# A change to a kernel

A Trainium2 kernel in Tile. Each change is traced through the code before it is run; then its result is given, and at the end why.

## The inputs

From the reference program:

~~~python
D_MODEL = 2048
BATCH = 1
SEQ = 256
DEPTH = 1
DEC_BATCH = 1
DEC_SEQ = 32
PAST_LEN = 256
CHUNK = 64
Q_BLOCK = 128
HEAD_DIM = 128
SELF_WIDTH = 1536
DIFF_HEADS = SELF_WIDTH // (2 * HEAD_DIM)
DIFF_VDIM = 2 * HEAD_DIM
SB_HEADS = SELF_WIDTH // HEAD_DIM
MEM_HEADS = 4
MEM_WIDTH = MEM_HEADS * HEAD_DIM
MIX_WIDTH = SELF_WIDTH + MEM_WIDTH
N_MEM = 256
IN_WIDTH = 3 * SELF_WIDTH + MEM_WIDTH
N_BUCKETS = 32
MAX_DISTANCE = 128
PEER_HEADS = 8
PEER_QDIM = 256
N_KEYS = 128
N_EXPERTS = N_KEYS * N_KEYS
PEER_TOPK = 16
PEER_BLOCK = 256
N_MIXERS = 2
N_DIFF = (DEPTH + 1) // 2
ALPHA = (2 * DEPTH) ** 0.25
BETA = (8 * DEPTH) ** -0.25
LN_EPS = 1e-5
kernel_name = "hybrid_diffattn_stickbreak_peer_stream_step"
_drawn_inputs = setup_inputs
def setup_inputs(seed: int = 0) -> dict:
    key = jax.random.key(seed)
    ks = jax.random.split(key, 20)
    def nrm(k, shape, scale):
        return jax.random.normal(k, shape, jnp.float32) * scale
    return {
        "x_prompt": nrm(ks[0], (BATCH, SEQ, D_MODEL), 1.0),
        "x_sample": nrm(ks[1], (DEC_BATCH, DEC_SEQ, D_MODEL), 1.0),
        "cache_self_k": nrm(ks[2], (DEPTH, DEC_BATCH, PAST_LEN, SELF_WIDTH), 1.0),
        "cache_self_v": nrm(ks[3], (DEPTH, DEC_BATCH, PAST_LEN, SELF_WIDTH), 1.0),
        "cache_mem_k": nrm(ks[4], (DEPTH, DEC_BATCH, N_MEM, MEM_HEADS, HEAD_DIM), 1.0),
        "cache_mem_v": nrm(ks[5], (DEPTH, DEC_BATCH, N_MEM, MEM_HEADS, HEAD_DIM), 1.0),
        "mem_prompt": nrm(ks[6], (BATCH, N_MEM, D_MODEL), 1.0),
        "w_in": nrm(ks[7], (DEPTH, D_MODEL, IN_WIDTH), D_MODEL ** -0.5),
        "w_o": nrm(ks[8], (DEPTH, MIX_WIDTH, D_MODEL), BETA * MIX_WIDTH ** -0.5),
        "w_mem_k": nrm(ks[9], (DEPTH, D_MODEL, MEM_WIDTH), D_MODEL ** -0.5),
        "w_mem_v": nrm(ks[10], (DEPTH, D_MODEL, MEM_WIDTH), D_MODEL ** -0.5),
        "rel_bias_table": nrm(ks[11], (N_BUCKETS, DIFF_HEADS), 0.5),
        "diff_lambda": nrm(ks[12], (N_DIFF, 4, HEAD_DIM), 0.1),
        "diff_subln_g": 1.0 + nrm(ks[13], (N_DIFF, DIFF_VDIM), 0.02),
        "ln_g": 1.0 + nrm(ks[14], (DEPTH, 2, D_MODEL), 0.02),
        "ln_b": nrm(ks[15], (DEPTH, 2, D_MODEL), 0.02),
        "peer_w_q": nrm(ks[16], (DEPTH, D_MODEL, PEER_HEADS * PEER_QDIM), D_MODEL ** -0.5),
        "peer_sub_keys": nrm(ks[17], (DEPTH, PEER_HEADS, 2, N_KEYS, PEER_QDIM // 2), (PEER_QDIM // 2) ** -0.5),
        "peer_u": nrm(ks[18], (DEPTH, N_EXPERTS, D_MODEL), D_MODEL ** -0.5),
        "peer_v": nrm(ks[19], (DEPTH, N_EXPERTS, D_MODEL), BETA * PEER_HEADS ** -0.5),
    }
def setup_inputs(seed=0):
    import zlib
    import numpy as np
    out = dict(_drawn_inputs(seed))
    spreads = {}
    factors = {'diff_subln_g': 5.358, 'cache_mem_k': 4.225, 'cache_mem_v': 3.358}
    for name, (base, spread) in spreads.items():
        noise = np.random.default_rng([zlib.crc32(name.encode()), seed]).standard_normal(out[name].shape)
        drawn = base * np.exp(spread * noise) if base else spread * noise
        out[name] = __import__('jax').numpy.asarray(drawn.astype(out[name].dtype))
    for name, factor in factors.items():
        out[name] = (out[name] * factor).astype(out[name].dtype)
    return out
~~~

## The kernel

This version passes the check below. Parts that the changes do not touch are left out, as marked.

~~~python
from collections import deque
from contextlib import ExitStack
import concourse.bass as bass
import concourse.tile as tile
from concourse import mybir
from concourse._compat import with_exitstack
from concourse.masks import make_identity
F32 = mybir.dt.float32
F32R = mybir.dt.float32r
I32 = mybir.dt.int32
U32 = mybir.dt.uint32
AF = mybir.ActivationFunctionType
OP = mybir.AluOpType
AX = mybir.AxisListType
P = 128
D = 2048
DT = 16
NTOK = 288
ND = 224
NPROMPT = 256
NNEW = 32
SW = 1536
HEADS = 6
MEMH = 4
ALPHA = 2.0 ** 0.25
EPS = 1e-5
SCALE = 128.0 ** -0.5
LAM_INIT = 0.8 - 0.6
NEG = -1.0e30
NREL = 416
K = 16
NKEY = 128
SPLIT = 96
AHEAD = 2
RAW = 3
G0 = 64
GFIRST = 40
VEND = 226
URATE = 0.38
@with_exitstack
def tile_stream_step(ctx: ExitStack, tc, xT_d, xn_d, memT_d, ckT_d, cv_d, cmkT_d, cmv_d,
                     win_d, wo_d, wmk_d, wmv_d, rel_d, hot_d, lam_d, sub_d, lncol_d, lnrow_d,
                     wq_d, keys_d, ut_d, u_d, v_d,
                     y_o, kT_o, v_o, mkT_o, mv_o, dbg=None, stop=None):
    nc = tc.nc
    dbg = dbg or {}
    def dump(name, src):
        if name in dbg:
            nc.gpsimd.dma_start(dbg[name], src)
    const = ctx.enter_context(tc.tile_pool(name="const", bufs=1))
    strm = ctx.enter_context(tc.tile_pool(name="strm", bufs=3))
    psA = ctx.enter_context(tc.tile_pool(name="psA", bufs=4, space=bass.MemoryType.PSUM))
    psB = ctx.enter_context(tc.tile_pool(name="psB", bufs=4, space=bass.MemoryType.PSUM))
    dram = ctx.enter_context(tc.tile_pool(name="dram", bufs=1, space=bass.MemoryType.DRAM))
    ctx.enter_context(tc.manual_schedule())
    bank = [0]
    def num():
        bank[0] += 1
        return bank[0]
    def pa():
        return psA.tile([P, 512], F32, tag="a", name=f"pa{num()}")
    def pb():
        return psB.tile([P, 512], F32, tag="b", name=f"pb{num()}")
    def split_to(hi, lo, raw):
        nc.scalar.copy(hi, raw)
        nc.vector.tensor_sub(lo, raw, hi.bitcast(F32))
    keep = ctx.enter_context(tc.tile_pool(name="keep", bufs=1))
    x1g = keep.tile([P, D], F32, tag="x1g", name="x1g")
    e1T = keep.tile([P, ND], F32, tag="e1T", name="e1T")
    e2T = keep.tile([P, ND], F32, tag="e2T", name="e2T")
    gT = keep.tile([P, ND], F32, tag="gT", name="gT")
    ne1T = keep.tile([P, ND], F32, tag="ne1T", name="ne1T")
    ngT = keep.tile([P, ND], F32, tag="ngT", name="ngT")
    gidx = keep.tile([P, 2, 64], I32, tag="gidx", name="gidx")
    ggate = keep.tile([P, 64], F32, tag="ggate", name="ggate")
    gact = keep.tile([P, 2, 64], F32, tag="gact", name="gact")
    x1T_s = dram.tile([DT, P, ND], F32, tag="x1Ts", name="x1Ts")
    oTs = ExitStack()
    oTp = oTs.enter_context(tc.tile_pool(name="oTp", bufs=1, side="right"))
    oTh = oTp.tile([P, DT, NTOK], F32R, tag="oTh", name="oTh")
    oTl = oTp.tile([P, DT, NTOK], F32R, tag="oTl", name="oTl")
    xs = ExitStack()
    xp = xs.enter_context(tc.tile_pool(name="xp", bufs=1))
    xh = xp.tile([P, DT, NTOK], F32R, tag="xh", name="xh")
    xl = xp.tile([P, DT, NTOK], F32R, tag="xl", name="xl")
    mkT = xp.tile([P, MEMH, NPROMPT], F32, tag="mkT", name="mkT")
    mv = xp.tile([P, 2, 512], F32, tag="mv", name="mv")
    ms = ExitStack()
    memp = ms.enter_context(tc.tile_pool(name="memp", bufs=1, side="right"))
    memh = memp.tile([P, DT, NPROMPT], F32R, tag="memh", name="memh")
    meml = memp.tile([P, DT, NPROMPT], F32R, tag="meml", name="meml")
    def flat(t, a, b):
        return t[:, a:b].rearrange("p a b -> p (a b)")
    def mem_chunk(c):
        a, b = 4 * c, 4 * c + 4
        return flat(memT_d, a, b), 1024, flat(memh, a, b), flat(meml, a, b)
    def x_chunk(c):
        a, b = 3 * c, min(3 * c + 3, DT)
        return flat(xT_d, a, b), (b - a) * NTOK, flat(xh, a, b), flat(xl, a, b)
    def weight(src):
        return src, 1024, None, None
    M = [mem_chunk(c) for c in range(4)]
    X = [x_chunk(c) for c in range(6)]
    MK = [weight(wmk_d[h, half]) for h in range(MEMH) for half in range(2)]
    MV = [weight(wmv_d[u]) for u in range(8)]
# ... lines 106 to 111 left out
        A1_TILES += [("k", h, c, 12 + 2 * h + c) for c in range(2)]
        if 1 <= h <= MEMH:
            A1_TILES.append(("m", h - 1, 0, 35 + h))
    plan += [weight(win_d[t, half]) for *_, t in A1_TILES for half in range(2)]
    plan += [weight(wo_d[c, half]) for half in range(2) for c in range(4)]
    plan += [weight(wo_d[c, half]) for c in range(4, DT) for half in range(2)]
    Q_TILES = [2 * (pr + 4 * r) + c for pr in range(4) for r in range(2) for c in range(2)]
    plan += [weight(wq_d[t, half]) for half in range(2) for t in Q_TILES[:2]]
    plan += [weight(wq_d[t, half]) for t in Q_TILES[2:] for half in range(2)]
    plan += [weight(ut_d[i, half]) for i in range(NKEY) for half in range(2)]
    plan += [weight(v_d[i * P:(i + 1) * P, half * 1024:(half + 1) * 1024]) for half in range(2) for i in range(NKEY)]
    loaded, parts = {}, {}
    at = {"load": 0, "split": 0, "take": 0}
    def stream(n, ahead=AHEAD):
        while at["split"] <= min(n + ahead, len(plan) - 1):
            k = at["split"]
            while at["load"] <= min(k, len(plan) - 1):
                load_next()
            src, cols, hi, lo = plan[k]
            if hi is None:
                hi = strm.tile([P, 1024], F32R, tag="hi", name=f"hi{k}")
                lo = strm.tile([P, 1024], F32R, tag="lo", name=f"lo{k}")
                parts[k] = (hi, lo)
            split_to(hi, lo, loaded.pop(k)[:, :cols])
            at["split"] += 1
        while at["load"] <= min(n + RAW, len(plan) - 1):
            load_next()
    def load_next():
        k = at["load"]
        src, cols, _, _ = plan[k]
        raw = strm.tile([P, 1024], F32, tag="raw", name=f"raw{k}")
        nc.sync.dma_start(raw[:, :cols], src)
        loaded[k] = raw
        at["load"] += 1
    def take(ahead=AHEAD):
        while plan[at["take"]][2] is not None:
            at["take"] += 1
        n = at["take"]
        at["take"] += 1
        stream(n, ahead)
        return parts.pop(n)
    stages = []
    slow = deque()
    pace = {"rate": 0.0, "left": 0.0}
    def tick():
        for g in list(stages):
            try:
                next(g)
            except StopIteration:
                stages.remove(g)
        pace["left"] = min(pace["left"] + pace["rate"], 2.0 * pace["rate"])
        while pace["left"] > 0 and slow:
            try:
                pace["left"] -= next(slow[0])
            except StopIteration:
                slow.popleft()
    def drain(gen):
        for _ in gen:
            pass
    def mm_unit(ps, half, mh, ml, n, ticks=(3, 7)):
        hi, lo = take()
        for k in range(8):
            d = half * 8 + k
            wh, wl = hi[:, k * P:(k + 1) * P], lo[:, k * P:(k + 1) * P]
            nc.tensor.matmul(ps[:, :n], wh, mh[:, d, :n], start=(d == 0), stop=False)
            nc.tensor.matmul(ps[:, :n], wh, ml[:, d, :n], start=False, stop=False)
            nc.tensor.matmul(ps[:, :n], wl, mh[:, d, :n], start=False, stop=(d == DT - 1))
            if k in ticks:
                tick()
    def proj(mh, ml, n):
        ps = pa()
        for half in range(2):
            mm_unit(ps, half, mh, ml, n)
        return ps
    def rsqrt(pool, out, v, n, rows=P):
        t = pool.tile([P, 3, n], F32, tag=f"rs{n}", name=f"rs{num()}")[:rows]
        nc.vector.tensor_scalar(t[:, 0], v, EPS, None, op0=OP.add)
        nc.scalar.activation(t[:, 1], t[:, 0], AF.Sqrt)
        nc.vector.reciprocal(t[:, 1], t[:, 1])
        nc.vector.tensor_mul(t[:, 2], t[:, 1], t[:, 1])
        nc.vector.tensor_mul(t[:, 2], t[:, 2], t[:, 0])
        nc.vector.tensor_scalar(t[:, 2], t[:, 2], -0.5, 1.5, op0=OP.mult, op1=OP.add)
        nc.vector.tensor_mul(out, t[:, 1], t[:, 2])
    stream(-1)
    ident = const.tile([P, P], F32, tag="ident", name="ident")
    make_identity(nc, ident)
    identr = const.tile([P, P], F32R, tag="identr", name="identr")
    nc.vector.tensor_copy(identr, ident)
    iota = const.tile([P, NKEY], F32, tag="iota", name="iota")
    nc.gpsimd.iota(iota, pattern=[[1, NKEY]], base=0, channel_multiplier=0,
                   allow_small_or_imprecise_dtypes=True)
    lncol = const.tile([P, 2, DT], F32, tag="lncol", name="lncol")
    nc.gpsimd.dma_start(lncol, lncol_d)
    hot = memp.tile([32, NREL], F32, tag="hot", name="hot")
    nc.gpsimd.dma_start(hot, hot_d)
    rel = memp.tile([32, HEADS], F32, tag="rel", name="rel")
    nc.gpsimd.dma_start(rel, rel_d)
    relb = memp.tile([32, HEADS, P], F32, tag="relb", name="relb")
    bvec = memp.tile([P, HEADS, NREL], F32, tag="bvec", name="bvec")
    W = HEADS * NREL
    bias_s = dram.tile([P, W], F32, tag="bias", name="bias_s")
    def bias_job():
        nc.vector.tensor_copy(relb, rel.unsqueeze(2).to_broadcast([32, HEADS, P]))
        yield
        for h in range(HEADS):
            ps = pb()
            nc.tensor.matmul(ps[:, :NREL], relb[:, h], hot, start=True, stop=True)
            yield
            nc.scalar.copy(bvec[:, h], ps[:, :NREL])
        nc.gpsimd.dma_start(bias_s, bvec.rearrange("p a b -> p (a b)"))
# ... lines 222 to 229 left out
        hi, lo = take()
# ... lines 231 to 239 left out
    for t in range(2):
        nc.scalar.copy(mv[:, t], pv[t])
    nc.gpsimd.dma_start(mv_o.rearrange("(t p) c -> p t c", p=P), mv)
    while stages:
        tick()
    ms.close()
    ats = ExitStack()
    att = ats.enter_context(tc.tile_pool(name="att", bufs=1, side="right"))
    wk = ats.enter_context(tc.tile_pool(name="wk", bufs=2, side="right"))
    b0 = att.tile([P, HEADS, P], F32, tag="b0", name="b0")
    b1 = att.tile([P, HEADS, 2 * P], F32, tag="b1", name="b1")
    bS = att.tile([NNEW, HEADS, NTOK], F32, tag="bS", name="bS")
    bs = bias_s[:]
    def diag(off, rows, n):
        return bass.AP(tensor=bs.tensor, offset=bs.offset + off, ap=[[W - 1, rows], [NREL, HEADS], [1, n]])
    nc.gpsimd.dma_start(b0, diag(288, P, P))
    nc.gpsimd.dma_start(b1, diag(160, P, 2 * P))
    nc.gpsimd.dma_start(bS, diag(32, NNEW, NTOK))
    lamv = att.tile([P, 4, P], F32, tag="lamv", name="lamv")
    nc.gpsimd.dma_start(lamv, lam_d.unsqueeze(0).to_broadcast([P, 4, P]))
    subg = att.tile([P, 2 * P], F32, tag="subg", name="subg")
    nc.gpsimd.dma_start(subg, sub_d.to_broadcast([P, 2 * P]))
    cmk = att.tile([P, MEMH, 256], F32, tag="cmk", name="cmk")
    nc.gpsimd.dma_start(cmk, cmkT_d)
    cmv = att.tile([P, 2, 512], F32, tag="cmv", name="cmv")
    nc.gpsimd.dma_start(cmv, cmv_d)
    lams = att.tile([P, 4], F32, tag="lams", name="lams")
    lamt = att.tile([P, P], F32, tag="lamt", name="lamt")
    neglam = lams[:, 3:4]
    def setup_job():
        nc.vector.memset(b0[0:64, :, 64:128], NEG)
        nc.vector.memset(b1[0:64, :, 192:256], NEG)
        yield
        for j in range(2):
            nc.vector.scalar_tensor_tensor(lamt, lamv[:, 2 * j], 1.0, lamv[:, 2 * j + 1], op0=OP.mult, op1=OP.mult,
                                           accum_out=lams[:, j:j + 1])
        yield
        nc.scalar.activation(lams[:, 0:2], lams[:, 0:2], AF.Exp)
        yield
        nc.vector.tensor_sub(lams[:, 2:3], lams[:, 1:2], lams[:, 0:1])
        nc.vector.tensor_scalar(neglam, lams[:, 2:3], -LAM_INIT, None, op0=OP.add)
    def out_T(ps, kt):
        split_to(oTh[:, kt], oTl[:, kt], ps[:, :NTOK])
    def diff_attend(h, qT, kT, vT, ck, cv):
        vn = wk.tile([P, 2, 256], F32, tag="vn", name=f"vn{h}", bufs=1)
        vs = wk.tile([NNEW, 256], F32, tag="vs", name=f"vs{h}", bufs=1)
        tv, ts = pb(), pb()
        for t in range(2):
            for c in range(2):
                nc.tensor.transpose(tv[:, (2 * t + c) * P:(2 * t + c + 1) * P], vT[:, c, t * P:(t + 1) * P], ident)
        for c in range(2):
            nc.tensor.transpose(ts[:NNEW, c * P:(c + 1) * P], vT[:, c, NPROMPT:NTOK], ident)
        yield
        nc.scalar.copy(vn.rearrange("p a b -> p (a b)"), tv)
        nc.scalar.copy(vs, ts[:NNEW, :256])
        nc.gpsimd.dma_start(v_o[0:NPROMPT, h * 256:(h + 1) * 256].rearrange("(t p) c -> p t c", p=P), vn)
        nc.gpsimd.dma_start(v_o[NPROMPT:NTOK, h * 256:(h + 1) * 256], vs)
        TT = ((0, P, P, b0), (P, P, 2 * P, b1), (NPROMPT, NNEW, NTOK, bS))
        L = [wk.tile([P, 2, nk], F32, tag=f"L{t}", name=f"L{h}_{t}", bufs=1)[:rows]
             for t, (_, rows, nk, _) in enumerate(TT)]
        st = [wk.tile([P, 12], F32, tag=f"st{t}", name=f"st{h}_{t}")[:rows] for t, (_, rows, _, _) in enumerate(TT)]
# ... lines 301 to 307 left out
        for t in range(2):
            nk, bt = TT[t][2:]
            nc.vector.scalar_tensor_tensor(L[t], pl[t][:, :2 * nk].rearrange("p (c k) -> p c k", c=2), SCALE,
                                           bt[:, h].unsqueeze(1).to_broadcast([P, 2, nk]), op0=OP.mult, op1=OP.add)
        ps = [pb(), pb()]
        for c in range(2):
# ... lines 314 to 319 left out
        for t in range(2):
            nc.vector.tensor_reduce(out=st[t][:, 0:2], in_=L[t], op=OP.max, axis=AX.X)
            nc.vector.tensor_scalar(st[t][:, 2:4], st[t][:, 0:2], -1.0, None, op0=OP.mult)
        yield
        nc.vector.tensor_reduce(out=st[2][:, 0:2], in_=L[2], op=OP.max, axis=AX.X)
        nc.vector.tensor_scalar(st[2][:, 2:4], st[2][:, 0:2], -1.0, None, op0=OP.mult)
        def expo(t):
            for c in range(2):
                nc.scalar.activation(L[t][:, c], L[t][:, c], AF.Exp, bias=st[t][:, 2 + c:3 + c],
                                     accum_out=st[t][:, 4 + c:5 + c])
        w = [wk.tile([P, nk], F32, tag=f"w{t}", name=f"w{h}_{t}", bufs=1)[:rows]
             for t, (_, rows, nk, _) in enumerate(TT)]
        def weights(t):
            rows = TT[t][1]
            nc.vector.reciprocal(st[t][:, 6:8], st[t][:, 4:6])
            nc.vector.scalar_tensor_tensor(st[t][:, 8:9], st[t][:, 7:8], neglam[:rows], st[t][:, 4:5],
                                           op0=OP.mult, op1=OP.mult)
            nc.vector.scalar_tensor_tensor(w[t], L[t][:, 1], st[t][:, 8:9], L[t][:, 0], op0=OP.mult, op1=OP.add)
# ... lines 338 to 345 left out
        wT = [wk.tile([P, nb, rows], F32, tag=f"wT{t}", name=f"wT{h}_{t}", bufs=1)
# ... lines 347 to 368 left out
        o = [wk.tile([P, 256], F32, tag=f"o{t}", name=f"o{h}_{t}", bufs=1)[:rows] for t, (_, rows, _, _) in enumerate(TT)]
        sq = wk.tile([P, 256], F32, tag="sq", name=f"sq{h}", bufs=1)
        ss = wk.tile([P, 2, 3], F32, tag="ss", name=f"ss{h}")
# ... lines 372 to 382 left out
        rsqrt(wk, ss[:, 1], ss[:, 0], 3)
        nc.vector.tensor_scalar(ss[:, 1], ss[:, 1], 1.0 - LAM_INIT, None, op0=OP.mult)
        yield
        yield
# ... lines 387 to 398 left out
    def mem_attend(h, mq):
        TT = ((0, P, mkT[:, h]), (P, P, mkT[:, h]), (NPROMPT, NNEW, cmk[:, h]))
# ... lines 401 to 404 left out
        st = [wk.tile([P, 4], F32, tag=f"ms{t}", name=f"ms{h}_{t}")[:rows] for t, (_, rows, _) in enumerate(TT)]
        p = [wk.tile([P, 256], F32, tag=f"o{t}", name=f"mp{h}_{t}", bufs=1)[:rows] for t, (_, rows, _) in enumerate(TT)]
        yield
        for t in range(3):
            nc.vector.tensor_reduce(out=st[t][:, 0:1], in_=pl[t], op=OP.max, axis=AX.X)
            nc.vector.tensor_scalar(st[t][:, 1:2], st[t][:, 0:1], -SCALE, None, op0=OP.mult)
        yield
        for t in range(3):
            nc.scalar.activation(p[t], pl[t], AF.Exp, bias=st[t][:, 1:2], scale=SCALE, accum_out=st[t][:, 2:3])
        yield
        for t in range(3):
            nc.vector.reciprocal(st[t][:, 3:4], st[t][:, 2:3])
            nc.vector.tensor_scalar(p[t], p[t], st[t][:, 3:4], None, op0=OP.mult)
        yield
        tp = [pb(), pb()]
# ... lines 420 to 425 left out
        pT = wk.tile([P, 2, NTOK], F32, tag="pT", name=f"pT{h}", bufs=1)
# ... lines 427 to 440 left out
    def attend_chain():
        while True:
            while attends:
                busy.append(1)
                yield from attends.popleft()
                busy.pop()
                yield
            yield
    chain = attend_chain()
    stages.append(chain)
    T = {}
    for nm, h, c, _ in A1_TILES:
        if nm == "v" and c == 0:
            T = {}
            ck = wk.tile([P, 2, 256], F32, tag="ck", name=f"ck{h}")
            nc.gpsimd.dma_start(ck, ckT_d[:, h])
            cv = wk.tile([P, 2, 256], F32, tag="cv", name=f"cv{h}")
            nc.gpsimd.dma_start(cv, cv_d[:, :, h * 256:(h + 1) * 256])
        ps = proj(xh, xl, NTOK)
        if nm == "m":
            mq = wk.tile([P, NTOK], F32, tag="mq", name=f"mq{h}")
# ... lines 462 to 464 left out
        if c == 0:
            T[nm] = wk.tile([P, 2, NTOK], F32, tag=nm + "T", name=f"{nm}T{h}")
# ... lines 467 to 471 left out
    for c in range(4):
        mm_unit(pw[c], 0, oTh, oTl, NTOK, ticks=(1, 3, 5, 7))
    while attends or busy:
        tick()
    stages.remove(chain)
# ... lines 477 to 479 left out
    if stop == "A1":
        oTs.close()
        return
    x1s = ExitStack()
    x1p = x1s.enter_context(tc.tile_pool(name="x1p", bufs=1))
    x1h = x1p.tile([P, DT, NTOK], F32R, tag="x1h", name="x1h")
    x1l = x1p.tile([P, DT, NTOK], F32R, tag="x1l", name="x1l")
    qp = x1s.enter_context(tc.tile_pool(name="qp", bufs=2))
    keys = qp.tile([P, 16, NKEY], F32, tag="keys", name="keys", bufs=1)
    ns = ExitStack()
    nat = ns.enter_context(tc.tile_pool(name="nat", bufs=1))
    nwk = ns.enter_context(tc.tile_pool(name="nwk", bufs=3))
    xn = nat.tile([P, 3, D], F32, tag="xn", name="xn")
# ... lines 493 to 495 left out
    grow = nat.tile([P, 2, D], F32, tag="grow", name="grow")
    nc.gpsimd.dma_start(grow, lnrow_d[:, 0].unsqueeze(0).to_broadcast([P, 2, D]))
    nc.gpsimd.dma_start(keys, keys_d)
    stat = nat.tile([P, 3, DT, 6], F32, tag="stat", name="stat")
    mvr = nat.tile([P, 3, 4], F32, tag="mvr", name="mvr")
    def residual(c, ps):
        ot = nwk.tile([P, 3, P], F32, tag="ot", name=f"ot{c}", bufs=5)
        nc.scalar.copy(ot[:, 0:2].rearrange("p a b -> p (a b)"), ps[:, 0:256])
        nc.scalar.copy(ot[:, 2].rearrange("p (a b) -> p a b", a=2),
                       ps[:, ND:NTOK].unsqueeze(1).to_broadcast([P, 2, 64]))
        for _ in range(max(1, 8 - c)):
            yield
# ... lines 508 to 513 left out
                                       op0=OP.mult, op1=OP.add)
        for t in range(3):
            nc.vector.bn_stats(stat[:, t, c], xc[:, t])
    def start_residual(c, ps):
        g = residual(c, ps)
        next(g)
        stages.append(g)
    for c in range(4):
        mm_unit(pw[c], 1, oTh, oTl, NTOK)
        start_residual(c, pw[c])
    for c in range(4, DT):
        start_residual(c, proj(oTh, oTl, NTOK))
    while stages:
        tick()
    for t in range(3):
        nc.vector.bn_aggr(mvr[:, t, 0:2], stat[:, t].rearrange("p a b -> p (a b)"))
    rsqrt(nat, mvr[:, :, 2], mvr[:, :, 1], 3)
    nc.vector.scalar_tensor_tensor(mvr[:, :, 3], mvr[:, :, 0], -1.0, mvr[:, :, 2], op0=OP.mult, op1=OP.mult)
    oTs.close()
    dump("r1", xn)
    xcs = ExitStack()
    xcp = xcs.enter_context(tc.tile_pool(name="xcp", bufs=1, side="right"))
    ux = xcp.tile([P, DT, 2, ND], F32R, tag="ux", name="ux")
    tks = ExitStack()
    tk = tks.enter_context(tc.tile_pool(name="tk", bufs=1, side="right"))
    tw = tks.enter_context(tc.tile_pool(name="tw", bufs=1, side="right"))
    s_all = tk.tile([P, 20, 2, NKEY], F32, tag="sall", name="s_all")
    best = tk.tile([P, 3, 8, K], F32, tag="best", name="best")
    e1n = tk.tile([P, 3, 8, K], F32, tag="e1n", name="e1n")
    e2n = tk.tile([P, 3, 8, K], F32, tag="e2n", name="e2n")
    gn = tk.tile([P, 3, 8, K], F32, tag="gn", name="gn")
    ROWS = (P, 96, P)
    def topk(units):
        V = nc.vector
        st = []
        for q, (t, h, u) in enumerate(units):
            R = ROWS[t]
            def new(tag, shape, dt=F32):
                return tw.tile([P] + shape, dt, tag=f"{tag}{q}", name=f"{tag}{t}_{h}")[:R]
            st.append(dict(R=R, s=s_all[:R, u], sv=new("sv", [2, K]), si=new("si", [2, K], U32), sf=new("sf", [2, K]),
                           s2=new("s2", [2, NKEY]), ca=new("ca", [K, K]), cb=new("cb", [K, K]), pos=new("pos", [K], U32),
                           ab=new("ab", [2, K], U32), abf=new("abf", [2, K]), bv=best[:R, t, h],
                           en=(e1n[:R, t, h], e2n[:R, t, h])))
        n = len(units)
        both = [(x, c) for c in range(2) for x in st]
        for x, c in both:
            V.max(out=x["sv"][:, c, 0:8], in_=x["s"][:, c])
        for x, c in both:
            V.max_index(out=x["si"][:, c, 0:8], in_max=x["sv"][:, c, 0:8], in_values=x["s"][:, c])
            if c == 0 and x is st[-1]:
                yield 0.64 * n
        yield 0.22 * n
        for x, c in both:
            V.match_replace(out=x["s2"][:, c], in_to_replace=x["sv"][:, c, 0:8], in_values=x["s"][:, c],
                            imm_value=-3.0e38)
        yield 0.43 * n
        for x, c in both:
            V.max(out=x["sv"][:, c, 8:16], in_=x["s2"][:, c])
        yield 0.43 * n
        for x, c in both:
            V.max_index(out=x["si"][:, c, 8:16], in_max=x["sv"][:, c, 8:16], in_values=x["s2"][:, c])
        for x in st:
            R = x["R"]
            V.tensor_tensor(out=x["ca"], in0=x["sv"][:, 0].unsqueeze(2).to_broadcast([R, K, K]),
                            in1=x["sv"][:, 1].unsqueeze(1).to_broadcast([R, K, K]), op=OP.add)
        yield 0.75 * n
        for x in st:
            V.tensor_copy(x["sf"], x["si"])
            x["cf"], x["c2"] = (x[k].rearrange("p a b -> p (a b)") for k in ("ca", "cb"))
        for x in st:
            V.max(out=x["bv"][:, 0:8], in_=x["cf"])
        yield 0.45 * n
        for x in st:
            V.match_replace(out=x["c2"], in_to_replace=x["bv"][:, 0:8], in_values=x["cf"], imm_value=-3.0e38)
        for x in st:
            V.max_index(out=x["pos"][:, 0:8], in_max=x["bv"][:, 0:8], in_values=x["cf"])
        yield 0.7 * n
        for x in st:
            V.max(out=x["bv"][:, 8:16], in_=x["c2"])
        yield 0.35 * n
        for x in st:
            V.max_index(out=x["pos"][:, 8:16], in_max=x["bv"][:, 8:16], in_values=x["c2"])
        for x in st:
            V.tensor_scalar(x["ab"][:, 0], x["pos"], 4, None, op0=OP.logical_shift_right)
        for x in st:
            V.tensor_scalar(x["ab"][:, 1], x["pos"], 15, None, op0=OP.bitwise_and)
        for x in st:
            V.tensor_copy(x["abf"], x["ab"])
        yield 0.6 * n
        for c, key in ((0, "ca"), (1, "cb")):
            for x in st:
                R = x["R"]
                V.tensor_tensor(out=x[key], in0=iota[:R, 0:K].unsqueeze(1).to_broadcast([R, K, K]),
                                in1=x["abf"][:, c].unsqueeze(2).to_broadcast([R, K, K]), op=OP.is_equal)
        yield 0.7 * n
        for c, key in ((0, "ca"), (1, "cb")):
            for x in st:
                V.tensor_tensor(out=x[key], in0=x[key], in1=x["sf"][:, c].unsqueeze(1).to_broadcast([x["R"], K, K]),
                                op=OP.mult)
        yield 0.7 * n
        for c, key in ((0, "ca"), (1, "cb")):
            for x in st:
                V.tensor_reduce(out=x["en"][c], in_=x[key], op=OP.add, axis=AX.X)
        yield 0.7 * n
    def gates(t, nh):
        R = ROWS[t]
        g = gn[:R, t, :nh]
        bt = best[:R, t, :nh]
        sm = tw.tile([P, 2, 8], F32, tag="gsm", name=f"gsm{t}")[:R, :, :nh]
        nc.vector.tensor_tensor(out=g, in0=bt, in1=bt[:, :, 0:1].to_broadcast([R, nh, K]), op=OP.subtract)
        yield 0.8
        nc.scalar.activation(g, g, AF.Exp)
        yield 1.6
        nc.vector.tensor_reduce(out=sm[:, 0], in_=g, op=OP.add, axis=AX.X)
        nc.vector.reciprocal(sm[:, 1], sm[:, 0])
        nc.vector.tensor_tensor(out=g, in0=g, in1=sm[:, 1].unsqueeze(2).to_broadcast([R, nh, K]), op=OP.mult)
        yield 0.6
    def dense_choice(t):
        yield from gates(t, 8)
        R = ROWS[t]
        for src, dst in ((e1n, e1T), (e2n, e2T), (gn, gT)):
            tp = pb()
            nc.tensor.transpose(tp[:, :R], src[:R, t].rearrange("p h k -> p (h k)"), ident[:R, :R])
            yield 0.8
            nc.scalar.copy(dst[:, t * P:t * P + R], tp[:, :R])
            yield 0.8
        ts = slice(t * P, t * P + R)
        nc.vector.tensor_scalar(ne1T[:, ts], e1T[:, ts], -1.0, None, op0=OP.mult)
        nc.vector.tensor_scalar(ngT[:, ts], gT[:, ts], -1.0, None, op0=OP.mult)
        yield 0.3
    flags = {}
    def gathered_choice():
        yield from gates(2, 4)
        nc.vector.tensor_copy(ggate, gn[:, 2, 0:4].rearrange("p h k -> p (h k)"))
        ef = tw.tile([P, 2, 64], F32, tag="ef", name="ef")
        nc.vector.scalar_tensor_tensor(ef[:, 0], e1n[:, 2, 0:4].rearrange("p h k -> p (h k)"), 128.0,
                                       e2n[:, 2, 0:4].rearrange("p h k -> p (h k)"), op0=OP.mult, op1=OP.add)
        nc.vector.tensor_scalar(ef[:, 1], ef[:, 0], 2.0, 1.0, op0=OP.mult, op1=OP.add)
        nc.vector.tensor_scalar(ef[:, 0], ef[:, 0], 2.0, None, op0=OP.mult)
        nc.vector.tensor_copy(gidx, ef)
        dump("gidx", gidx)
        dump("ggate", ggate)
        flags["gathered"] = True
        yield 0.5
    def rows_job():
        for a in range(2):
            cs = slice(a * 1024, (a + 1) * 1024)
            nc.vector.tensor_mul(x1g[:, cs], xn[:, 2, cs], grow[:, 0, cs])
            yield 1.15
            nc.vector.tensor_add(x1g[:, cs], x1g[:, cs], grow[:, 1, cs])
            yield 1.15
        ns.close()
        dump("x1g", x1g)
    def copy_job():
        for d4 in range(4):
            ds = slice(4 * d4, 4 * d4 + 4)
            nc.scalar.copy(ux[:, ds, 0], x1h[:, ds, :ND].bitcast(F32))
            yield
            nc.scalar.copy(ux[:, ds, 1], x1l[:, ds, :ND].bitcast(F32))
            yield
    def normed_rows(c2):
        cw = slice(c2 * 256, (c2 + 1) * 256)
        for t in range(2):
            nc.scalar.activation(xn[:, t, cw], xn[:, t, cw], AF.Identity, bias=mvr[:, t, 3:4], scale=mvr[:, t, 2:3])
        nc.vector.tensor_scalar(xn[:, 2, cw], xn[:, 2, cw], mvr[:, 2, 2:3], mvr[:, 2, 3:4], op0=OP.mult, op1=OP.add)
    def normed_turn(c):
        tp = pb()
        cs = slice(c * P, (c + 1) * P)
        nc.tensor.transpose(tp[:, 0:P], xn[:, 0, cs], ident)
        nc.tensor.transpose(tp[:, P:2 * P], xn[:, 1, cs], ident)
        nc.tensor.transpose(tp[:, 2 * P:NTOK], xn[32:64, 2, cs], ident[32:64, 32:64])
        return tp
    def normed_split(c, tp):
        xr = nwk.tile([P, NTOK], F32, tag="xr", name=f"xr{c}", bufs=6)
        nc.vector.tensor_scalar(xr, tp[:, :NTOK], lncol[:, 0, c:c + 1], lncol[:, 1, c:c + 1], op0=OP.mult, op1=OP.add)
        split_to(x1h[:, c], x1l[:, c], xr)
        nc.gpsimd.dma_start(x1T_s[c], xr[:, :ND])
    def scores(qT, h, r, c, sp, s2):
        kk = keys[:, 2 * h + c]
        yield
        nc.tensor.matmul(sp[:, c * P:(c + 1) * P], qT[:, 0:P], kk, start=True, stop=True)
        nc.tensor.matmul(sp[:96, 256 + c * P:256 + (c + 1) * P], qT[:, P:ND], kk, start=True, stop=True)
        nc.tensor.matmul(s2[64 * r:64 * r + 64, c * P:(c + 1) * P], qT[:, ND:NTOK], kk, start=True, stop=True)
        yield
        if c == 1:
            nc.scalar.copy(s_all[:, h].rearrange("p a b -> p (a b)"), sp[:, :256])
            nc.scalar.copy(s_all[:96, 8 + h].rearrange("p a b -> p (a b)"), sp[:96, 256:])
            if r == 1:
                pr = h - 4
                nc.scalar.copy(s_all[:, 16 + pr].rearrange("p a b -> p (a b)"), s2[:, :256])
                if pr % 2:
                    at1 = min(1, len(slow))
# ... lines 706 to 709 left out
    tiles = [(pr, r, c) for pr in range(4) for r in range(2) for c in range(2)]
    banks = {}
    def done(q, ps):
        pr, r, c = tiles[q]
        h = pr + 4 * r
        if r == 0 and c == 0:
            banks["s2"] = pb()
        if c == 0:
            banks["sp"] = pb()
        qT = qp.tile([P, NTOK], F32, tag="qT", name=f"qT{q}")
        nc.scalar.copy(qT, ps[:, :NTOK])
        stages.append(scores(qT, h, r, c, banks["sp"], banks["s2"]))
    pq = [pa(), pa()]
    normed_rows(0)
# ... lines 724 to 761 left out
    gat = ctx.enter_context(tc.tile_pool(name="gat", bufs=3))
    tmpp = ctx.enter_context(tc.tile_pool(name="tmpp", bufs=2))
    bigs = ExitStack()
    bigA = bigs.enter_context(tc.tile_pool(name="bigA", bufs=1)).tile([P, SPLIT, ND], F32, tag="bigA", name="bigA")
    big = [(0, SPLIT, bigA)]
    def hrow(i):
        return bigA[:, i] if i < SPLIT else big[1][2][:, i - SPLIT]
    u_rows = u_d.rearrange("e (a d) -> (e a) d", a=2)
    v_rows = v_d.rearrange("e (a d) -> (e a) d", a=2)
    class Rows:
        def __init__(self, table, name, use):
            self.table, self.name, self.use = table, name, use
            self.tiles, self.used = {}, 0
        def fetch(self, g):
            s, a = divmod(g, 2)
            if g < 128:
                t = gat.tile([P, 1024], F32, tag="rows", name=f"{self.name}{s}_{a}")
                nc.gpsimd.indirect_dma_start(out=t, out_offset=None, in_=self.table,
                                             in_offset=bass.IndirectOffsetOnAxis(ap=gidx[:, a, s:s + 1], axis=0))
                self.tiles[g] = t
        def upto(self, n):
            while self.used < min(n, 128):
                g = self.used
                if g == 0:
                    for k in range(3):
                        self.fetch(k)
                self.use(*divmod(g, 2), self.tiles.pop(g))
                self.fetch(g + 3)
                self.used += 1
    def use_u(s, a, rows):
        nc.vector.scalar_tensor_tensor(rows, rows, 1.0, x1g[:, a * 1024:(a + 1) * 1024], op0=OP.mult, op1=OP.mult,
                                       accum_out=gact[:, a, s:s + 1])
    def one_hots(t0):
        Bt = big[2].tile([P, 2, NKEY], F32, tag="ohB", name=f"ohB{t0}")
        At = big[2].tile([P, 2, NKEY], F32, tag="ohA", name=f"ohA{t0}")
        nc.vector.tensor_tensor(out=Bt, in0=iota.unsqueeze(1).to_broadcast([P, 2, NKEY]),
                                in1=e2T[:, t0:t0 + 2].unsqueeze(2).to_broadcast([P, 2, NKEY]), op=OP.is_equal)
        for j in range(2):
            t = t0 + j
            nc.scalar.activation(At[:, j], iota, AF.Abs, bias=ne1T[:, t:t + 1])
            nc.scalar.activation(At[:, j], At[:, j], AF.Relu, bias=gT[:, t:t + 1], scale=ngT[:, t:t + 1])
        return Bt, At
    def gate_in(t0, ps, done):
        pg = ps.rearrange("p (t i) -> p i t", t=4)
        for i0, n, bt in big[:2]:
            a = min(max(done - i0, 0), n)
            if a > 0:
                sl = bt[:, 0:a, t0:t0 + 4]
                nc.vector.tensor_tensor(out=sl, in0=sl, in1=pg[:, i0:i0 + a], op=OP.mult)
            if a < n:
                nc.vector.tensor_copy(bt[:, a:n, t0:t0 + 4], pg[:, i0 + a:i0 + n])
    def finish_act(i, ps, gated):
        small = tmpp.tile([P, ND], F32R, tag="small", name=f"small{i}")
# ... lines 815 to 820 left out
        else:
            tmp = tmpp.tile([P, ND], F32, tag="tmp", name=f"tmp{i}")
# ... lines 823 to 827 left out
    def gate_jobs():
        hots, banks = {}, {}
        n2 = ND // 2
        for j in range(n2 + 4):
# ... lines 832 to 844 left out
            else:
                yield None
    gates_it = None
    gated = 0
    ug = Rows(u_rows, "ur", use_u)
    g_from = None
    pace["rate"] = URATE
    for i in range(NKEY):
        ps = pa()
        for half in range(2):
# ... lines 855 to 864 left out
            if i == G0 - 1 and half == 0:
# ... lines 866 to 868 left out
                bigB = bigs.enter_context(tc.tile_pool(name="bigB", bufs=1)).tile([P, NKEY - SPLIT, ND], F32, tag="bigB",
                                                                                 name="bigB")
                big.append((SPLIT, NKEY - SPLIT, bigB))
                ohs = ExitStack()
                big.append(ohs.enter_context(tc.tile_pool(name="ohp", bufs=2, side="right")))
                gates_it = gate_jobs()
            elif i >= G0:
                got = next(gates_it, None)
                if got:
                    c, bank_ps = got
                    gate_in(4 * c, bank_ps, i)
                    gated = 4 * c + 4
            if "gathered" in flags:
                if g_from is None:
                    g_from = n
                if i < G0:
                    ug.upto(GFIRST * (n + 1 - g_from) // (2 * G0 - g_from))
                else:
                    ug.upto(GFIRST + (128 - GFIRST) * (n + 1 - 2 * G0) // (2 * (NKEY - G0) - 4))
        g = finish_act(i, ps, gated)
        next(g)
# ... lines 890 to 896 left out
    vw = ctx.enter_context(tc.tile_pool(name="vw", bufs=2, side="right"))
    yT = ctx.enter_context(tc.tile_pool(name="yp", bufs=1, side="right")).tile([P, DT, ND], F32, tag="yT", name="yT")
    batches = {}
    def batch(b, pieces=1):
        if b < 64:
            i = 4 * (b % 32)
            bt, o = (bigA, i) if i < SPLIT else (bigB, i - SPLIT)
            hs = vw.tile([P, 4, 2, ND], F32R, tag="hs", name=f"hs{b}")
            w = 4 // pieces
            for q in range(pieces):
                split_to(hs[:, q * w:(q + 1) * w, 0], hs[:, q * w:(q + 1) * w, 1], bt[:, o + q * w:o + (q + 1) * w])
            batches[b] = hs
    batch(0, 4)
    vacc = x1g
    def gathered_h():
        nc.vector.tensor_add(gact[:, 0], gact[:, 0], gact[:, 1])
        nc.scalar.activation(gact[:, 0], gact[:, 0], AF.Gelu)
        yield 0.5
        nc.vector.tensor_mul(ggate, ggate, gact[:, 0])
        dump("hg", ggate)
        yield 0.1
        nc.vector.tensor_scalar(vacc[0:64], x1g[0:64], ALPHA, None, op0=OP.mult)
        nc.vector.memset(vacc[64:128], 0.0)
        flags["vacc"] = True
        yield 1.2
# ... lines 922 to 924 left out
    def use_v(s, a, rows):
        va = vacc[:, a * 1024:(a + 1) * 1024]
        nc.vector.scalar_tensor_tensor(va, rows, ggate[:, s:s + 1], va, op0=OP.mult, op1=OP.add)
    def evac(half, dt, acc):
        d = half * 8 + dt
        nc.vector.scalar_tensor_tensor(yT[:, d], yT[:, d], ALPHA, acc[:, :ND], op0=OP.mult, op1=OP.add)
        nc.vector.tensor_add(yT[:, d], yT[:, d], acc[:, ND:2 * ND])
    def stats(pool, rows, n):
        st = pool.tile([P, n, 6], F32, tag="nst", name=f"nst{num()}", bufs=2)[:rows]
        mr = pool.tile([P, 4], F32, tag="nmr", name=f"nmr{num()}", bufs=2)[:rows]
        return st, mr
    def scale_shift(pool, st, mr, rows):
        nc.vector.bn_aggr(mr[:, 0:2], st.rearrange("p a b -> p (a b)"))
        rsqrt(pool, mr[:, 2:3], mr[:, 1:2], 1, rows)
        nc.vector.scalar_tensor_tensor(mr[:, 3:4], mr[:, 0:1], -1.0, mr[:, 2:3], op0=OP.mult, op1=OP.mult)
    def ln_row(t, which, rows, c):
        nc.gpsimd.dma_start(t, lnrow_d[which:which + 1, 1, c * 1024:(c + 1) * 1024].to_broadcast([rows, 1024]))
    last = {}
    def finish_gathered():
        up = [gat.tile([P, 1024], F32, tag="rows", name=f"up{c}") for c in range(2)]
# ... lines 945 to 952 left out
        gb = [gat.tile([P, 1024], F32, tag="rows", name=f"gb{j}") for j in range(2)]
# ... lines 954 to 961 left out
        for c in range(2):
# ... lines 963 to 970 left out
            if c == 0:
                gb = [gat.tile([P, 1024], F32, tag="rows", name=f"gb{2 + j}") for j in range(2)]
# ... lines 973 to 975 left out
        for c in range(2):
            ln_row(vacc[:, c * 1024:(c + 1) * 1024], 0, P, c)
            t = gat.tile([P, 1024], F32, tag="rows", name=f"bb{c}")
            ln_row(t, 1, P, c)
            last[c] = t
    vg = Rows(v_rows, "vr", use_v)
    v_from = None
    accs = None
    for half in range(2):
        for i in range(NKEY):
            n = half * NKEY + i
            if i == 0:
                before = accs
                accs = [None] * 8
            hi, lo = take()
            if i % 4 == 1:
                batch(n // 4 + 1)
            hs = batches[n // 4]
            for dt in range(8):
                if i == 0:
                    if before:
                        evac(half - 1, dt, before[dt])
                    accs[dt] = pa() if dt < 4 else pb()
                wh, wl = hi[:, dt * P:(dt + 1) * P], lo[:, dt * P:(dt + 1) * P]
                nc.tensor.matmul(accs[dt][:, :2 * ND], wh, hs[:, i % 4].rearrange("p a t -> p (a t)"), start=(i == 0),
                                 stop=False, skip_group_check=True)
                nc.tensor.matmul(accs[dt][:, :ND], wl, hs[:, i % 4, 0], start=False, stop=(i == NKEY - 1),
                                 skip_group_check=True)
            if i % 4 == 3:
# ... lines 1005 to 1007 left out
            if "vacc" in flags and vg.used < 128:
                if v_from is None:
                    v_from = n
                vg.upto(128 * (n + 1 - v_from) // (VEND - v_from))
# ... lines 1012 to 1016 left out
    fin = ctx.enter_context(tc.tile_pool(name="fin", bufs=1))
    for dt in range(8):
        evac(1, dt, accs[dt])
    rows2 = (P, 96)
    nat2 = {}
    sm = [stats(fin, rows2[t], 4) for t in range(2)]
    for g in range(4):
        for t in range(2):
            R = rows2[t]
# ... lines 1026 to 1028 left out
            nat2[g, t] = tp
            nc.vector.bn_stats(sm[t][0][:, g], tp[:R])
    for t in range(2):
        scale_shift(fin, sm[t][0], sm[t][1], rows2[t])
    for t in range(2):
        R = rows2[t]
        mr = sm[t][1]
        for g in range(4):
            cs = slice(g * 512, (g + 1) * 512)
            o = fin.tile([P, 512], F32, tag=f"o{t}_{g}", name=f"fo{t}_{g}")[:R]
# ... lines 1039 to 1043 left out
def _bucket_hot():
    import numpy as np
    rel = np.arange(NREL) - 288
    n = np.abs(rel)
    big = 8 + sum((n >= t).astype(np.int64) for t in (12, 16, 23, 32, 46, 64, 91))
    b = np.where(rel > 0, 16, 0) + np.where(n < 8, n, big)
    return (np.arange(32)[:, None] == b[None, :]).astype(np.float32)
def _layout(i):
    import numpy as np
    def c(a):
        return np.ascontiguousarray(a)
    def wtile(w):
        return c(w.reshape(2, 8, P, w.shape[1] // P, P).transpose(3, 0, 2, 1, 4).reshape(-1, 2, P, 1024))
    x = np.concatenate([i["x_prompt"][0], i["x_sample"][0]], 0)
    xn = np.stack([x[0:128], x[128:256], np.concatenate([x[224:288], x[224:288]], 0)], 1)
    ln = np.stack([i["ln_g"][0], i["ln_b"][0]], 0)
    return {
        "xT": c(x.reshape(NTOK, DT, P).transpose(2, 1, 0)),
        "xn": c(xn),
# ... lines 1063 to 1077 left out
        "wq": wtile(i["peer_w_q"][0]),
        "keys": c(i["peer_sub_keys"][0].transpose(3, 0, 1, 2).reshape(P, 16, NKEY)),
        "ut": c(i["peer_u"].reshape(P, P, 2, 8, P).transpose(0, 2, 4, 3, 1).reshape(P, 2, P, 1024)),
        "u": c(i["peer_u"][0]),
        "v": c(i["peer_v"][0]),
    }
_OUTS = [("y", (NTOK, D)), ("kT", (SW, NTOK)), ("vn", (NTOK, SW)), ("mkT", (512, 256)), ("mvn", (256, 512))]
def kernel(**inputs):
# ... lines 1086 to 1090 left out
    args = [nc.dram_tensor("in_" + n, a.shape, mybir.dt.from_np(a.dtype), kind="ExternalInput").ap()
            for n, a in arrays.items()]
    args += [nc.dram_tensor("out_" + n, s, F32, kind="ExternalOutput").ap() for n, s in _OUTS]
# ... lines 1094 to 1097 left out
    k = kT.T
    return (y[None, :256], y[None, 256:], np.ascontiguousarray(k[None, None, :256]), v[None, None, :256],
            np.ascontiguousarray(mkT.T).reshape(1, 1, 256, 4, 128), mv.reshape(1, 1, 256, 4, 128),
            np.ascontiguousarray(k[None, None, 256:]), v[None, None, 256:])
~~~

## The check

Each version is built for the chip and then run in the instruction-level simulator with its race detector on. The run must end, and the outputs must be finite and agree with the reference within bounds. A version can fail by a data race, a semaphore race, a deadlock, NaN or inf, wrong values, a read of memory that it has not written, or a refusal by the build. The simulator fills memory that was never written with NaN and refuses most reads of bytes that still belong to an earlier tile. Tile gives a tile its slot at its first write; tiles of one tag take their slots in the order in which the code first writes them, while other ready work may be reordered; a deadlock over slots is found when the kernel is built.

## Change 1, to the kernel above

~~~diff
--- before.py
+++ after.py
@@ -32,7 +32,7 @@
 NKEY = 128
 SPLIT = 96
 AHEAD = 2
-RAW = 3
+RAW = 4
 G0 = 64
 GFIRST = 40
 VEND = 226
@@ -139,7 +139,7 @@
     def load_next():
         k = at["load"]
         src, cols, _, _ = plan[k]
-        raw = strm.tile([P, 1024], F32, tag="raw", name=f"raw{k}")
+        raw = strm.tile([P, 1024], F32, tag="raw", name=f"raw{k}", bufs=RAW)
         nc.sync.dma_start(raw[:, :cols], src)
         loaded[k] = raw
         at["load"] += 1
@@ -267,6 +267,8 @@
     lamt = att.tile([P, P], F32, tag="lamt", name="lamt")
     neglam = lams[:, 3:4]
     def setup_job():
+        for _ in range(14):
+            yield
         nc.vector.memset(b0[0:64, :, 64:128], NEG)
         nc.vector.memset(b1[0:64, :, 192:256], NEG)
         yield
@@ -541,17 +543,17 @@
     best = tk.tile([P, 3, 8, K], F32, tag="best", name="best")
     e1n = tk.tile([P, 3, 8, K], F32, tag="e1n", name="e1n")
     e2n = tk.tile([P, 3, 8, K], F32, tag="e2n", name="e2n")
-    gn = tk.tile([P, 3, 8, K], F32, tag="gn", name="gn")
+    gn = best
     ROWS = (P, 96, P)
     def topk(units):
         V = nc.vector
         st = []
         for q, (t, h, u) in enumerate(units):
             R = ROWS[t]
-            def new(tag, shape, dt=F32):
-                return tw.tile([P] + shape, dt, tag=f"{tag}{q}", name=f"{tag}{t}_{h}")[:R]
+            def new(tag, shape, dt=F32, share=None):
+                return tw.tile([P] + shape, dt, tag=f"{share or tag}{q}", name=f"{tag}{t}_{h}")[:R]
             st.append(dict(R=R, s=s_all[:R, u], sv=new("sv", [2, K]), si=new("si", [2, K], U32), sf=new("sf", [2, K]),
-                           s2=new("s2", [2, NKEY]), ca=new("ca", [K, K]), cb=new("cb", [K, K]), pos=new("pos", [K], U32),
+                           s2=new("s2", [2, NKEY]), ca=new("ca", [K, K]), new=new, pos=new("pos", [K], U32),
                            ab=new("ab", [2, K], U32), abf=new("abf", [2, K]), bv=best[:R, t, h],
                            en=(e1n[:R, t, h], e2n[:R, t, h])))
         n = len(units)
@@ -579,6 +581,7 @@
         yield 0.75 * n
         for x in st:
             V.tensor_copy(x["sf"], x["si"])
+            x["cb"] = x["new"]("cb", [K, K], share="s2")
             x["cf"], x["c2"] = (x[k].rearrange("p a b -> p (a b)") for k in ("ca", "cb"))
         for x in st:
             V.max(out=x["bv"][:, 0:8], in_=x["cf"])
@@ -645,7 +648,7 @@
     def gathered_choice():
         yield from gates(2, 4)
         nc.vector.tensor_copy(ggate, gn[:, 2, 0:4].rearrange("p h k -> p (h k)"))
-        ef = tw.tile([P, 2, 64], F32, tag="ef", name="ef")
+        ef = tw.tile([P, 2, 64], F32, tag="ca0", name="ef")
         nc.vector.scalar_tensor_tensor(ef[:, 0], e1n[:, 2, 0:4].rearrange("p h k -> p (h k)"), 128.0,
                                        e2n[:, 2, 0:4].rearrange("p h k -> p (h k)"), op0=OP.mult, op1=OP.add)
         nc.vector.tensor_scalar(ef[:, 1], ef[:, 0], 2.0, 1.0, op0=OP.mult, op1=OP.add)
~~~

### Trace

1. The hunks, in the diff's order.
- `RAW = 4`: loads in `stream` run one tile further ahead.
- `load_next`: tag `raw` in `strm` gets `bufs=RAW`, four slots of [128,1024] fp32 instead of three.
- `setup_job`: 14 yields before the `b0`/`b1` memsets and the `lams`/`neglam` chain.
- `gn = best`: the gates live in `best` [128,3,8,16]; tile `gn` goes.
- `new(..., share=None)`: the tag becomes `share or tag` plus `q`; `cb` leaves the dict and `new` enters it.
- `cb` [K,K] is created later, with tag `s2{q}`, pool `tw`, one slot.
- `ef` [128,2,64] takes tag `ca0`.

2. Raw slots. `stream(-1)` splits while `split <= 1`: load 0, split 0, load 1, split 1. It then loads while `load <= 3`: raw2, raw3. In `stream(n)` splits reach n+2 and loads reach n+4. For n=0, split 2 comes first, then load 4, which takes the slot of raw0, whose readers `nc.scalar.copy(hi, raw)` and `tensor_sub(lo, raw, ...)` were already issued. For n=100, load 104 follows raw100, and splits have reached 102. At the end both bounds clamp to `len(plan) - 1`. When `take` skips the M and X entries, n jumps, and the inner `while at["load"] <= min(k, ...)` still loads k just before split k. Load n+4 reuses the slot of raw n, exactly as load n+3 did with three slots; with `ahead` of 0 or more, split n is issued before it. Every `raw` tile comes from this one line, so `bufs` is consistent. No slot cycle arises.

3. Space. `strm` is open for the whole kernel, so every phase grows by 1024 × 4 = 4096 bytes a partition. In the top-k phase the savings are `gn` 3·8·16·4 = 1536, `cb` 1024 per unit index q, and `ef` 512. With two units that is 1536 + 2048 + 512 = 4096, an even trade; the `topk` calls are left out, so the unit count is not printed. The other phases have no saving.
- Attention phase, printed tiles: `strm` 10 × 4096 = 40960. `const` 512+512+512+128 = 1664. `keep` 8192 + 5·896 + 512+256+512 = 13952. `oTp` 2·18432 = 36864. `xp` 36864+4096+4096 = 45056. `att` 3072+6144+6912+2048+1024+4096+4096+16+512 = 27920. Running sum 166416.
- `wk`: vn 2048, vs 1024, L 1024+2048+2304, w 512+1024+1152, o 3072, sq 1024, pT 2304, ck and cv 8192, mq 2304, q/k/vT 3·2·2304 = 13824, st/ms/ss/rs about 500, together about 42400, plus `wT`, whose `nb` is left out (one block per 128 keys would give about 1900).
- The total is about 210700. The Trainium skill, page "SBUF — State Buffer", gives about 208 KiB = 212992 usable after the descriptor scratch. The printed tiles fit with roughly 2 KiB to spare; padding of small tiles, `make_identity` internals and the left-out lines are not counted.
- Expert phase: 40960 + 1664 + 13952 + `ux` 28672 + `bigA` 86016 + `gat` 12288 + `tmpp` 3584 = 187136. With `bigB` 28672 it would be 215808, and 211712+ before the change; whether `ux` and `bigB` coexist is settled here: `ux` is needed by all 128 `ut` trips and `bigB` opens at i = 63. Step 4 rechecks this sum.

4. Recheck. `ux` is 16·2·224·4 = 28672, `bigA` 96·224·4 = 86016, `bigB` 32·224·4 = 28672. Adding again: 40960+1664 = 42624; +13952 = 56576; +28672 = 85248; +86016 = 171264; +12288 = 183552; +3584 = 187136; +28672 = 215808; `ohp` 2·2·1024 = 4096 gives 219904. Without the new slot the passing kernel would hold 215808, already above 212992. The passing kernel therefore refutes 212992 as this build's limit, unless left-out lines 855 to 868 change what is live. The same page gives 224 KiB = 229376 active, which leaves 9472 bytes over 219904. Before i = 63, `tk` is live instead: 187136 + `s_all` 20480 + three tiles 4608 = 212224 plus `tw`, about 2600 per unit. The old figure was 209664 plus about 3600 per unit plus 512. With four units that is 222700 new against 224700 old; with two they are equal. The tightest phase does not grow for two or more units. No printed total shows an overflow.

5. Delayed `setup_job`. Is `b0` or `neglam` read before it is set? A late memset gives unmasked logits, and a late `neglam` gives an unwritten read. `proj` runs two `mm_unit` calls with ticks at k = 3 and 7, so four ticks a tile. Fourteen yields end within 3.5 tiles: memsets on step 15, `neglam` on step 18. `diff_attend(h, qT, kT, vT, ...)` needs v, q and k, each for c = 0 and 1 (`T[nm]` is [P,2,NTOK]), so six projections, 24 ticks, pass before head 0 can be queued. The first reader, `bt[:, h]` in the `L[t]` line, comes after that. The line that appends `setup_job` is left out; it sets up attention and is defined before the `A1_TILES` loop. On that count 18 < 24, a margin of six ticks.

6. `gn = best`. `gates` has `g` and `bt` on the same bytes: `tensor_tensor(out=g, in0=bt, in1=bt[:, :, 0:1].to_broadcast(...), op=subtract)`. Element k=0 becomes 0 while `in1` still needs it for k=1..15. If the engine re-read the written value, later elements would hold b_k instead of b_k − b_0, and the softmax would be wrong for that head. The Trainium skill, page "VectorE: DVE Perf Modes", discusses overlap only for single-source two-port ops; for an in-place broadcast input it does not say. This is one instruction on one engine, so no pair of accesses is left unordered. With inputs read before the output is stored, the values equal the old ones. This point rests on simulator evaluation and stays open as a wrong-values risk. The remaining ops were already in place on `g`. `bv` is last read by `max_index(pos[:, 8:16], in_max=bv[:, 8:16])`, before `gates` for that t. `topk` writes all of `best[:R, t, h]` that `gates` reads, and the transpose takes `src[:R, t]` only.

7. `cb` on tag `s2{q}`. Both are 1024 bytes: 2·128·4 and 16·16·4. The last read of `s2` is `max_index(out=si[:, c, 8:16], in_values=s2[:, c])`. The first write of `cb` is `match_replace(out=c2, ...)`, two yields later, covering all 256 elements. The closure `new` reads `R`, `t`, `h`, `q`, which are loop variables of the enclosing generator, bound late. When `x["new"]` runs, the loop has ended, so every unit gets the last unit's q, R, t and h.

8. Following that. For n units, all n `cb` tiles get tag `s2{n-1}`, one slot in `tw` (`bufs=1`), and the same name. The loop `for x in st: V.match_replace(out=x["c2"], ...)` writes cb of unit 0, then cb of unit 1. Unit 1's tile needs the slot, which frees only after unit 0's last reader, `tensor_reduce(out=en[1], in_=cb)`. That reader is written much later, and the schedule is `tc.manual_schedule()`. If vector order follows the code, the second `match_replace` waits for instructions behind it: a cycle. The calls are left out, but `tag{q}`, `n = len(units)` and the `for x in st` interleave are built for several units. The statement that other ready work may be reordered could let unit 0's chain finish first, since it needs nothing from unit 1's `cb`; under a manual schedule that is doubtful. The repeated name could also be refused.

9. `ef` on `ca0`: 512 bytes in a 1024 slot, both halves written before `tensor_copy(gidx, ef)`. `slow` runs one generator at a time, so no `ca` tile is midway.

10. Weighing. The late-bound `q` puts several live `cb` tiles on one slot, and that is met at build, ahead of anything in the run. A name refusal or a space refusal is possible but not shown by printed lines. The in-place subtract would show only at run time. The forecast is a slot deadlock.

Verdict before the run: it deadlocks (chance of passing: 17 in 100).

### Result

The version deadlocked.

~~~text
DeadlockException: Deadlock detected!
Tile cb0_4_5870 (needed by I-5886, InstMatchReplace from kernel.py::590) is waiting for a slot of tag 's21' of pool 'tw' (bufs=1); all of that tag's slots are held by cb0_4_5868.
Tile raw156_5979 (needed by I-5980, InstDMACopy from kernel.py::143) is waiting for a slot of tag 'raw' of pool 'strm' (bufs=4); all of that tag's slots are held by raw152_5810, raw153_5853, raw154_5896, raw155_5931.
Tile hi155_6012 (needed by I-6014, InstTensorCopy from kernel.py::65) is waiting for a slot of tag 'hi' of pool 'strm' (bufs=3); all of that tag's slots are held by hi152_5892, hi153_5927, hi154_5975.
If the tiles on a line above must be live at the same time, raise bufs= for their tag or give some of them another tag.
  line 1097, in kernel: with tile.TileContext(nc) as tc:
~~~

## Trying a fix

Steps 7 and 8 found this fault: `new` reads its loop variables late. The first line shows both `cb` tiles named `cb0_4` on tag `s21`: 5868 holds the one slot and 5870 waits at I-5886. Binding `q`, `t`, `h` and `R` when `new` is defined supplies separate tags.

~~~diff
--- before.py
+++ after.py
@@ -551,5 +551,5 @@
         for q, (t, h, u) in enumerate(units):
             R = ROWS[t]
-            def new(tag, shape, dt=F32, share=None):
+            def new(tag, shape, dt=F32, share=None, q=q, t=t, h=h, R=R):
                 return tw.tile([P] + shape, dt, tag=f"{share or tag}{q}", name=f"{tag}{t}_{h}")[:R]
             st.append(dict(R=R, s=s_all[:R, u], sv=new("sv", [2, K]), si=new("si", [2, K], U32), sf=new("sf", [2, K]),
~~~

Each unit's `cb` now takes its own `s2{q}` slot, whose last reader, the second `max_index` over `s2`, comes before the first write of `cb`, so no wait points backwards. The `raw` and `hi` waits should go with the first. For two units the space is an even trade. The main remaining risk is the in-place subtract in `gates`, whose broadcast input lies in its output; a smaller one is the six-tick margin of `setup_job`. A pass is likely. Chance of passing: 84 in 100.

The patched version stopped with an error in the simulator.

~~~text
RuntimeError: an output partially overlaps an input of the same instruction, and the engine reads and writes as it goes rather than reading the whole input first, so it would read bytes it has already written. Use disjoint tensors, an exact alias, or a layout whose writes trail its reads.
~~~

### A second try, on top of the first

The slot deadlock is gone, and a second fault that it hid shows. The message names no line; the printed line that fits is the first `tensor_tensor` of `gates`, the risk of step 6. With `gn = best`, `g` and `bt` are the same [R, nh, 16] bytes. `in0=bt` is an exact alias of `out=g`, but `in1=bt[:, :, 0:1]` covers only element 0 of each 16, which the instruction overwrites and still needs for elements 1 to 15. Before change 1, `gn` was a tile of its own. A repair must hold those maxima outside `best` before the subtract. `sm` is free then: `sm[:, 0]` is first written by the later sum, so it can carry the nh values. A separate `gn` would instead undo the 1536-byte saving.

~~~diff
--- before.py
+++ after.py
@@ -624,5 +624,6 @@
         bt = best[:R, t, :nh]
         sm = tw.tile([P, 2, 8], F32, tag="gsm", name=f"gsm{t}")[:R, :, :nh]
-        nc.vector.tensor_tensor(out=g, in0=bt, in1=bt[:, :, 0:1].to_broadcast([R, nh, K]), op=OP.subtract)
+        nc.vector.tensor_copy(sm[:, 0], bt[:, :, 0])
+        nc.vector.tensor_tensor(out=g, in0=bt, in1=sm[:, 0].unsqueeze(2).to_broadcast([R, nh, K]), op=OP.subtract)
         yield 0.8
         nc.scalar.activation(g, g, AF.Exp)
~~~

The subtract now has one input that is an exact alias of its output and one in another tile, so the refusal should go, with the same values. `sm[:, 0]` is read by the subtract before `tensor_reduce` overwrites it, and no tile is added. The other printed in-place ops of `gates` and `topk` use exact aliases. What remains is a later fault in the unprinted lines or in the `setup_job` delay, so a pass is likely. Chance of passing: 88 in 100.

The patched version passed the check.

The run confirms both patches together in the simulator's check; neither the deadlock nor the overlap error returned. The patched version was not run on a chip. This cures both faults and gives up no part of the change, at the price of one vector copy a call. "A repair must hold those maxima outside `best`" is too strong: the subtract could do elements 1 to 15 first and element 0 after, or write a free tile. The first try's "For two units the space is an even trade" holds for the top-k phase alone; the phases without those savings each grow by the 4096 bytes of the new `raw` slot.

## Why change 1 failed

Two tiles of a one-slot tag cannot be live together; the code and the first message give this rule. A Python closure reads its enclosing variables when it is called. Before the change every call of `new` stood inside the loop over `units`, so each unit's `q` was current and each `cb` had its own tag.

The second rule comes from the simulator's error: an output may be an exact alias of an input, but may not partly overlap one unless its writes trail its reads, because the engine reads and writes as it goes. In `gates` the broadcast input names one element of each 16 in the output. Semaphores order instructions against each other, so none can help inside one instruction. The separate `gn` tile protected the subtract before the change.

On a chip. The build stops while the instructions are being ordered, so no program exists and nothing reaches a chip.

The trace in hindsight. Steps 7 and 8 decided the deadlock. Reordering did not break the cycle, and the build stopped on the slot, not on the repeated name.

Step 6 named the second fault and left it open. Its point that no pair of accesses is left unordered is beside the matter, since the overlap lies within one instruction. The second run settled it by an error, not by wrong values.

Step 4's "about 2600 per unit" and "about 3600 per unit" are low. Recounted, they are 128·5 + 64 + 2·1024 = 2752 and 3776; the two-unit equality stands. Its claim that the tightest phase does not grow for two or more units does not follow for two from its own sums: by them the top-k phase is 217728 before and after, while the phase with `bigB` and `ohp` grows from 215808 to 219904.

The patched version keeps `RAW = 4` and the 14 yields, so space and the delay of step 5 held in this check. Steps 3, 4, 5 and 8 leaned on left-out lines.

To carry over. When a tile-making helper defined inside a loop is stored and called after the loop, and does not bind the loop variables when it is defined, work out its tag string with the loop variables' final values. Then count how many tiles of that tag are live at once against its `bufs`. When two tiles are merged into one, check each instruction that read one and wrote the other: every input must be an exact alias of the output, lie apart from it, or be read ahead of the writes.
